# A change to a kernel

A Trainium2 kernel in raw Bass. Each change is traced through the code before it is run; then its result is given, and at the end why.

## The inputs

From the reference program:

~~~python
D_MODEL = 1024
BATCH = 1
SEQ = 512
DEPTH = 2
CONF_WIDTH = 512
CONF_KERNEL = 31
SC_WIDTH = 512
SC_KERNEL = 3
MLA_HEADS = 8
QK_NOPE = 64
QK_ROPE = 32
V_HEAD = 64
Q_LORA = 384
KV_LORA = 256
MLA_WIDTH = MLA_HEADS * V_HEAD
ROPE_THETA = 10000.0
Q_BLOCK = 128
N_BRANCH = 3
LN_EPS = 1e-5
RMS_EPS = 1e-6
DEEPNORM_ALPHA = (2 * DEPTH) ** 0.25
DEEPNORM_BETA = (8 * DEPTH) ** -0.25
ADA_SCALE = 0.5
IN_SIZES = (2 * CONF_WIDTH, CONF_WIDTH, 3 * SC_WIDTH, SC_WIDTH, Q_LORA, KV_LORA, QK_ROPE, MLA_WIDTH, N_BRANCH * D_MODEL)
D_IN = 2 * CONF_WIDTH + CONF_WIDTH + 3 * SC_WIDTH + SC_WIDTH + Q_LORA + KV_LORA + QK_ROPE + MLA_WIDTH + N_BRANCH * D_MODEL
CTX_LEN = 256
GRID_W = 64
N_MIXERS = 2
EXPAND = 2
D_INNER = EXPAND * D_MODEL
MLSTM_HEADS = 4
MLSTM_HEAD_DIM = D_INNER // MLSTM_HEADS
CHUNK = 64
CONV_K = 3
FOURIER_GROUPS = 8
FOURIER_GROUP_DIM = D_INNER // FOURIER_GROUPS
N_MLSTM_LAYERS = (DEPTH + 1) // 2
N_FOURIER_LAYERS = DEPTH // 2
EPS = 1e-6
H = MLSTM_HEADS
def setup_inputs(seed=0):
    out = dict(first_inputs(seed))
    for name, value in second_inputs(seed + 1).items():
        if name != "x":
            out[name + "_2"] = value
    return out
def setup_inputs(seed=0):
    import zlib
    import numpy as np
    out = dict(_drawn_inputs(seed))
    spreads = {}
    factors = {'b_ada': 8.0,
     'conv_a_w': 2.808,
     'conv_a_b': 8.0,
     'ln_a_g': 8.0,
     'ln_a_b': 8.0,
     'q_norm_g': 8.0,
     'kv_norm_g': 8.0,
     'w_uq': 8.0,
     'w_ukv': 4.372,
     'w_c_out': 4.558,
     'm_conv_b_2': 3.446,
     'm_b_i_2': 8.0}
    for name, (base, spread) in spreads.items():
        noise = np.random.default_rng([zlib.crc32(name.encode()), seed]).standard_normal(out[name].shape)
        drawn = base * np.exp(spread * noise) if base else spread * noise
        out[name] = __import__('jax').numpy.asarray(drawn.astype(out[name].dtype))
    for name, factor in factors.items():
        out[name] = (out[name] * factor).astype(out[name].dtype)
    return out
~~~

## The kernel

This version passes the check below. Parts that the changes do not touch are left out, as marked.

~~~python
from contextlib import ExitStack
import numpy as np
import concourse.bass as bass
from concourse import mybir
F32 = mybir.dt.float32
F32R = mybir.dt.float32r
I32 = mybir.dt.int32
ACT = mybir.ActivationFunctionType
ALU = mybir.AluOpType
AX = mybir.AxisListType.X
D = 1024
KT = D // 128
S = 512
L1 = 2
# ... lines 15 to 23 left out
CTX = 256
SEQ = CTX + S
# ... lines 26 to 28 left out
MH = 4
DH = E2 // MH
NC = DH // 128
FG = 8
FD = E2 // FG
# ... lines 34 to 36 left out
RING = 3
U_TMP = (0, 1, 3)
ADA_PARTS = 3 * D // S
PER_LAYER = 87
# ... lines 41 to 44 left out
NBLOCKS = BASE_F + 32 + 16
# ... lines 46 to 50 left out
for _l in range(L1):
# ... lines 52 to 64 left out
class Count:
# ... lines 66 to 73 left out
    def also(self, *label):
        assert label not in self.at, label
        self.at[label] = self.n
    def when(self, *label):
        return self.known[label] if self.known is not None else 1
def program(nc, io, known):
    ctx = ExitStack()
    with ctx:
# ... lines 82 to 88 left out
        KB = 1024
# ... lines 90 to 135 left out
        banks = [ctx.enter_context(nc.psum_tensor(f"bank{i}", [128, 512], F32)) for i in range(8)]
        x_park = nc.dram_tensor("x_park", [KT, 128, S], F32, kind="Internal").ap()
        pe_done, act_done, dve_done = sem("pe_done"), sem("act_done"), sem("dve_done")
# ... lines 139 to 149 left out
        kH, kL = at(124 * KB, [128, NC, SEQ], F32R), at(136 * KB, [128, NC, SEQ], F32R)
        qH, qL = at(148 * KB, [128, NC, S], F32R), at(156 * KB, [128, NC, S], F32R)
        qcH, qcL = at(164 * KB, [128, CTX], F32R), at(165 * KB, [128, CTX], F32R)
        xm_f = [at((166 + 3 * i) * KB, [128, SEQ]) for i in range(2)]
# ... lines 154 to 193 left out
        xm_park = nc.dram_tensor("xm_park", [MH, NC, 128, SEQ], F32, kind="Internal").ap()
        xc_park = nc.dram_tensor("xc_park", [MH, NC, 128, S], F32, kind="Internal").ap()
        s_park = nc.dram_tensor("s_park", [MH, 4, 128, SEQ], F32, kind="Internal").ap()
        ctx_landed, dft_landed, mask_landed = sem("ctx_landed"), sem("dft_landed"), sem("mask_landed")
        xm_parked, xc_parked = ([sem(f"{n}_parked{i}") for i in range(2)] for n in ("xm", "xc"))
        s_parked, xc_low = sem("s_parked"), sem("xc_low")
        xm_back, xc_back, s_back = sem("xm_back"), sem("xc_back"), sem("s_back")
        A_ORDER = [("x", 0, 0), ("gates", 0), ("x", 0, 1), ("x", 0, 2), ("x", 0, 3)]
        for h in range(MH):
            A_ORDER += [("x", h + 1, 0)] if h + 1 < MH else []
            A_ORDER += [("q", h, 0), ("q", h, 1), ("k", h, 0), ("k", h, 1)]
            A_ORDER += [("gates", h + 1)] + [("x", h + 1, c) for c in (1, 2, 3)] if h + 1 < MH else []
        AB = {key: BASE_A + i for i, key in enumerate(A_ORDER)}
        def B_Z(h): return BASE_B + PER_HEAD_B * h
        def B_W(h): return BASE_B + PER_HEAD_B * h + 8
        def B_FU(g): return BASE_F + (4 * g - 2 if g else 0)
# ... lines 210 to 215 stand in the diff
        cp, ca, cd = (Count(known and known[i]) for i in range(3))
        p, a, d = cp.mark, ca.mark, cd.mark
        P, A, Dn = cp.when, ca.when, cd.when
        def V(name, l=0, j=0, n=1):
# ... lines 220 to 239 left out
        def _(sp):
# ... lines 241 to 260 left out
            for l in range(L1):
                groups = ADA_PARTS // 2 - (l == L1 - 1)
                with sp.Fori(0, groups) as i:
                    load_two_groups(i, l)
                if l == L1 - 1:
                    load_two_groups(groups, l, ahead=0)
                last = PER_LAYER if l == 0 else NBLOCKS - PER_LAYER - RING
                with sp.Fori(24, last // RING) as i:
# ... lines 269 to 271 left out
        def _(pool):
# ... lines 273 to 279 left out
            for b in range(BASE_A, BASE_B):
                low_part(b, b % RING)
                for h in range(MH):
# ... lines 283 to 291 left out
        def _(act):
            split = [0]
            def split_to(n):
                while split[0] < min(n, NBLOCKS):
# ... lines 296 to 299 left out
                    act.activation(w_hi[b % RING][:], w_raw[b % RING][:], ACT.Copy).then_inc(weights_hi, 1)
# ... lines 301 to 315 left out
            def layer_out(l, j):
                act.wait_ge(dve_done, Dn(l, "x_norm", j))
                act.activation(x[:, j, :], x[:, j, :], ACT.Identity, bias=V("ln_b", l, j), scale=V("ln_g", l, j))\
                    .then_inc(act_done, a(l, "y", j))
            def u_high(l, j):
# ... lines 321 to 323 left out
                act.activation(uH[:, j, :], tmp[U_TMP[j % 3]][:], ACT.Copy).then_inc(act_done, a(l, "uH", j))
            def norm_squares(tiles, js, cols, label, tmp=tmp, ready=None):
                for j in js:
                    if ready:
                        act.wait_ge(*ready(j))
                    if j >= 2:
                        act.wait_ge(pe_done, P(*label, "sq", j - 2))
                    act.activation(tmp[j % 2][:, 0:cols], tiles[:, j, :], ACT.Square).then_inc(act_done, a(*label, "sq", j))
# ... lines 332 to 338 left out
            for l in range(L1):
                for j in range(KT):
                    if l:
                        layer_out(l - 1, j)
# ... lines 343 to 351 left out
                def evac(dst, bank, label, step, func=ACT.Copy, **kw):
# ... lines 353 to 356 left out
                def square(dst, src, label, j, free):
                    if free is not None:
                        act.wait_ge(pe_done, P(*free))
                    act.wait_ge(act_done, A(l, label, j))
                    act.activation(dst, src, ACT.Square).then_inc(act_done, a(l, label + "_sq", j))
# ... lines 362 to 371 left out
                for j in range(3):
                    act.wait_ge(dve_done, Dn(l, "qn", j))
                    act.activation(qnH[:, j, :], q_lat[:, j, :], ACT.Copy).then_inc(act_done, a(l, "qnH", j))
# ... lines 375 to 378 left out
                for j in range(2):
                    act.wait_ge(dve_done, Dn(l, "kn", j))
                    act.activation(knH[:, j, :], kv_lat[:, j, :], ACT.Copy).then_inc(act_done, a(l, "knH", j))
# ... lines 382 to 400 left out
                def probs_unit():
# ... lines 402 to 407 left out
                    act.activation(prob_t[:, u % 2, 0:n], banks[5][:, 0:n], ACT.Copy).then_inc(act_done, a(l, "probs_t", u))
# ... lines 409 to 430 left out
                for j in range(NA):
                    for k, name in enumerate(("xb", "gc", "gb", "bg")):
                        def mid(j=j, k=k, name=name):
                            act.wait_ge(pe_done, P(l, name, j))
                            if name == "xb":
                                if j:
                                    act.wait_ge(dve_done, Dn(l, "bc", j - 1))
                                act.activation(tmp[2][:], banks[k % 2][:], ACT.Copy).then_inc(act_done, a(l, "xb", j))
# ... lines 439 to 447 left out
                    act.activation(bH[:, j, :], tmp[1][:], ACT.Copy).then_inc(act_done, a(l, "bH", j))
# ... lines 449 to 458 left out
                for j in range(NA):
# ... lines 460 to 469 left out
                    act.activation(cH[:, j, :], tmp[1][:], ACT.Copy, scale=0.5).then_inc(act_done, a(l, "cH", j))
                def merge_gate(j, k):
                    q, c = divmod(j, 2)
# ... lines 473 to 500 left out
                for j in range(NA):
                    act.wait_ge(dve_done, Dn(l, "a_out", j))
                    act.activation(aH[:, j, :], a_acc[:, j, :], ACT.Copy, scale=0.25).then_inc(act_done, a(l, "aH", j))
                    if j:
                        merge_gate(1, j - 1)
                for q in range(4):
# ... lines 507 to 510 left out
                    for c in range(2):
# ... lines 512 to 516 left out
                        act.activation(mH[:, j, :], sig[3 * c][:], ACT.Copy, scale=0.5).then_inc(act_done, a(l, "mH", j))
                for j in range(KT):
# ... lines 519 to 523 left out
                    act.activation(tmp[j % 2][:], banks[j % 2][:], ACT.Copy, scale=ada[:, l, 2 * KT + j:2 * KT + j + 1])\
                        .then_inc(act_done, a(l, "wo", j))
                    split_to(B_O(l) + j + 1 + RING)
                    if j == 0:
# ... lines 528 to 530 left out
                        for i in range(KT):
                            src = io["x"][i] if l == 0 else x_park[i]
                            act.dma_start(x_old[:, i, :], src).then_inc(x_back, 16)
                    if l < L1 - 1:
# ... lines 535 to 541 left out
                    if 1 <= j <= 3:
                        norm_squares(ctx_x, range(3 * j - 3, min(3 * j, KT)), CTX, ("nc",), ctx_tmp)
# ... lines 544 to 546 left out
                        norm_high(cH2, i, CTX, ada[:, 3, i:i + 1], ("nc",), ctx_tmp)
                for j in range(KT):
                    act.wait_ge(dve_done, Dn(l, "x_cent", j))
                    if j >= 2:
                        act.wait_ge(pe_done, P(l, "x_sq", j - 2))
# ... lines 552 to 560 stand in the diff
            xms = [0]
            def xm_evac(h, c):
                n = xms[0]
                b = xm_f[c % 2]
                act.wait_ge(pe_done, P("xm", h, c))
                if h and c == 1:
                    act.wait_ge(s_parked, 64 * h)
                if n >= 2:
                    act.wait_ge(xm_parked[c % 2], 16 * (n // 2))
                    act.wait_ge(dve_done, Dn("xmL", *divmod(n - 2, NC)))
                act.activation(b[:, CTX:], banks[c % 2][:], ACT.Copy).then_inc(act_done, a("xm_l", h, c))
                act.activation(b[:, 0:CTX], banks[2 + c % 2][:, 0:CTX], ACT.Copy).then_inc(act_done, a("xm", h, c))
                act.wait_ge(act_done, A("xm", h, c))
                act.dma_start(xm_park[h, c], b[:]).then_inc(xm_parked[c % 2], 16)
                split_to(AB["x", h, c] + 1 + RING)
                if n:
# ... lines 577 to 605 stand in the diff
                    if h or e:
                        act.wait_ge(pe_done, P("gate_q", *divmod(NC * h + e - 1, NC)))
                        act.wait_ge(dve_done, Dn("qcL", *divmod(NC * h + e - 1, NC)))
# ... lines 609 to 614 stand in the diff
                    act.activation(kH[:, e, 0:CTX], banks[2 + e % 2][:, 0:CTX], ACT.Copy, scale=DH ** -0.5).then_inc(act_done, a("kcH", h, e))
                    if e % 2:
                        split_to(AB["k", h, e // 2] + 1 + RING)
                for i in range(4):
                    act.wait_ge(pe_done, P("scores", h, i))
                    if i:
                        act.wait_ge(s_parked, 16 * (4 * h + i))
# ... lines 622 to 638 stand in the diff
                act.activation(g_z[32:40, lo:hi], bank[96:104, 0:hi - lo], ACT.Copy).then_inc(act_done, a("g_low", lo))
            act.wait_ge(dve_done, Dn("g_abs"))
            act.activation(g_e[0:8, :], g_e[0:8, :], ACT.Exp).then_inc(act_done, a("g_exp"))
            act.wait_ge(act_done, A("g_exp"))
            act.activation(g_e[0:8, :], g_e[0:8, :], ACT.Ln, bias=ones[0:8, 0:1]).then_inc(act_done, a("g_ln"))
# ... lines 644 to 651 left out
            for i in range(2):
                act.wait_ge(xm_parked[i], 8 * NC * MH)
                act.wait_ge(xc_parked[i], 8 * NC * MH)
            act.wait_ge(s_parked, 64 * MH)
# ... lines 656 to 659 left out
            for h in range(MH):
# ... lines 661 to 664 left out
                for k in range(2):
                    act.wait_ge(pe_done, P("g_row", h, k))
                    act.activation(g_row[:, k, CTX:], banks[4 + k][:], ACT.Copy).then_inc(act_done, a())
                    act.activation(g_row[:, k, 0:CTX], banks[2 + k][:, 0:CTX], ACT.Copy).then_inc(act_done, a("g_row", h, k))
                def weights_dir(i):
# ... lines 670 to 679 left out
                    ca.also("w_dir", h, i)
                def values(tiles):
                    for t in tiles:
# ... lines 683 to 685 left out
                        act.activation(vH[:, t, :], banks[V_BANK[t]][:], ACT.Copy).then_inc(act_done, a("vH", h, t))
                def o_tanh(i):
                    act.wait_ge(pe_done, P("o", h, i))
                    act.wait_ge(dve_done, Dn("ya", *divmod(NC * h + i - 1, NC)) if h or i else Dn("m_cols"))
# ... lines 690 to 695 left out
                def turned(i):
                    act.wait_ge(pe_done, P("p_t", h, i))
                    if h or i:
                        act.wait_ge(pe_done, P("pv", *divmod(4 * h + i - 1, 4)))
                    act.activation(ptH[:, 0:CTX], banks[2][:, 0:CTX], ACT.Copy).then_inc(act_done, a())
                    act.activation(ptH[:, CTX:], banks[3][:], ACT.Copy).then_inc(act_done, a("ptH", h, i))
                def y_high(c):
# ... lines 703 to 705 left out
                    act.activation(yH[:, c, :], t2[2 + c % 2][:], ACT.Copy, scale=0.25).then_inc(act_done, a("yH", h, c))
# ... lines 707 to 724 left out
                if h + 1 < MH:
# ... lines 726 to 732 left out
                if h + 1 < MH:
# ... lines 734 to 738 left out
            norm_squares(x, range(KT), S, ("n1",), ready=lambda j: (dve_done, Dn("x2", MH - 1, j)))
# ... lines 740 to 745 left out
            act.activation(dft1H[:].rearrange("p k c -> p (k c)"), d_raw[:, 0:512], ACT.Copy).then_inc(act_done, a())
            act.activation(dft2H[:].rearrange("p k c -> p (k c)"), d_raw[:, 512:], ACT.Copy).then_inc(act_done, a("dftH"))
            def fu_evac(g):
                for c in range(2):
# ... lines 750 to 752 left out
                    act.activation(f_uH[:, c, :], banks[c][:], ACT.Copy).then_inc(act_done, a("f_uH", g, c))
                    split_to(B_FU(g) + c + 1 + RING)
            def fy_evac(g):
                for t in range(4):
# ... lines 757 to 759 left out
                    act.activation(f_yH[:, t, :], banks[F_BANK[t % 3]][:, 0:256], ACT.Copy).then_inc(act_done, a("f_yH", g, t))
            def fz_evac(g):
# ... lines 762 to 764 left out
                act.activation(f_b[:], banks[5][:, 0:HP], ACT.Copy, scale=V("not_first")).then_inc(act_done, a("f_b", g))
# ... lines 766 to 771 left out
                for c in range(2):
                    act.wait_ge(dve_done, Dn("fy", g, c))
                    act.activation(fyH[:, 2 * g + c, :], f_s[c][:], ACT.Copy, scale=0.5).then_inc(act_done, a("fyH", g, c))
# ... lines 775 to 785 left out
            norm_squares(x, range(KT), S, ("nf",), (f_s[0], f_s[1], f_rstd), ready=lambda j: (dve_done, Dn("x3", j)))
# ... lines 787 to 792 left out
        def _(dve):
            def wd(*label):
                dve.wait_ge(dve_done, Dn(*label) if label else cd.n)
            def wa(*label):
                dve.wait_ge(act_done, A(*label))
            def wp(*label):
                dve.wait_ge(pe_done, P(*label))
            def low(dst, src, hi, *label):
                dve.tensor_tensor(dst, src, hi.bitcast(F32), ALU.subtract).then_inc(dve_done, d(*label))
            def twice_sigmoid_times(dst, tanh, by, *label):
                dve.scalar_tensor_tensor(dst, tanh, 1.0, by, ALU.add, ALU.mult).then_inc(dve_done, d(*label))
            def low_of(scale, dst, src, hi, *label):
                dve.scalar_tensor_tensor(dst, src, scale, hi.bitcast(F32), ALU.mult, ALU.subtract).then_inc(dve_done, d(*label))
# ... lines 806 to 839 left out
            def first_ada_part(part):
# ... lines 841 to 846 left out
                for k in range(KT):
                    src, c = ada_first[4 * part + k // 2][:, k % 2, :], c_act[:, k, 0:1]
                    if k == 0:
                        dve.tensor_scalar(acc[:], src, c, None, ALU.mult).then_inc(dve_done, d())
                    else:
                        wd()
                        dve.scalar_tensor_tensor(acc[:], src, c, acc[:], ALU.mult, ALU.add).then_inc(dve_done, d())
                cd.also("ada_first", part)
            def ada_out(row, bias, first, n, at=0):
                dve.tensor_tensor(ada[:, row, first:first + n], banks[7][:, at + first:at + first + n],
                                  V("b_ada", bias, first, n), ALU.add).then_inc(dve_done, d())
            made = [0]
            def products(block):
                l, at = divmod(block, PER_LAYER)
                while made[0] < 16 * ADA_PARTS * (l + 1):
# ... lines 862 to 867 left out
                    acc, src, c = ada_acc[g % 2][which], ada_raw[k % 2], c_act[:, tile, col:col + 1]
                    dve.wait_ge(ada_landed[k % 2], 16 * (k // 2 + 1))
                    if tile == 0:
                        dve.wait_ge(ada_taken, 4 + 6 * l + g - 1)
                        dve.tensor_scalar(acc[:], src[:], c, None, ALU.mult).then_inc(ada_sums, 1)
                    else:
                        dve.wait_ge(ada_sums, made[0] - (l and 1))
                        dve.scalar_tensor_tensor(acc[:], src[:], c, acc[:], ALU.mult, ALU.add).then_inc(ada_sums, 1)
# ... lines 876 to 906 left out
            for l in range(L1):
# ... lines 908 to 975 left out
                unit, conv = [0], [0]
# ... lines 977 to 1005 left out
                def conv_a(n):
                    while n and conv[0] < conv_ready[0] * TAPS_A:
                        j, k = conv[0] // TAPS_A, conv[0] % TAPS_A
                        src = a_pad[:, j, k:k + S]
                        if k == 0:
                            wd()
                            dve.tensor_scalar(a_acc[:, j, :], src, V("conv_a_w", l, j * TAPS_A), V("conv_a_b", l, j),
                                              ALU.mult, ALU.add).then_inc(dve_done, d(l, "tap", j, 0))
                        else:
                            wd(l, "tap", j, k - 1)
                            dve.scalar_tensor_tensor(a_acc[:, j, :], src, V("conv_a_w", l, j * TAPS_A + k), a_acc[:, j, :],
                                                     ALU.mult, ALU.add).then_inc(dve_done, d(l, "tap", j, k))
                        conv[0] += 1
# ... lines 1019 to 1042 left out
                for j in range(NA):
# ... lines 1044 to 1071 left out
                    def mid(j=j):
# ... lines 1073 to 1076 left out
                        cd.also(l, "bsilu", j)
# ... lines 1078 to 1089 left out
                assert conv[0] == NA * TAPS_A
                for j in range(NA):
# ... lines 1092 to 1096 left out
                    cd.also(l, "csilu", j)
# ... lines 1098 to 1139 left out
                for which, (bias, _, row) in enumerate(ADA_PAIR[l]):
                    ada_out(row, bias, 0, 3 * KT, 3 * KT * which)
                cd.also("ada_out", l)
                dve.wait_ge(x_back, 16 * KT * (l + 1))
                for j in range(KT):
# ... lines 1145 to 1147 left out
                    if l == L1 - 1 and j == 5:
# ... lines 1149 to 1151 left out
                    if l == L1 - 1 and j == 6:
# ... lines 1153 to 1161 left out
            for j in range(KT):
                x_norm(L1 - 1, j)
            norm_scales(2, 0)
            norm_recip(S, ("n0",))
            norm_parts(x, uH, uL, range(KT), S, lambda j: ada[:, 2, j:j + 1], ("n0",))
            wd()
            dve.memset(grid_pad[:], 0.0).then_inc(dve_done, d())
            dve.memset(line_pad[:], 0.0).then_inc(dve_done, d())
            dve.memset(gate_w[:].bitcast(F32), 0.0).then_inc(dve_done, d("frames"))
# ... lines 1171 to 1196 stand in the diff
            def spread_gates(h):
                b = AB["gates", h]
                dve.wait_ge(weights_lo, b + 1)
                if h:
                    wp("gate_k", h - 1, NC - 1)
                wd()
                for n, src in enumerate((w_hi[b % RING], w_lo[b % RING])):
                    v = src[:, 0:12 * 16].bitcast(F32).rearrange("p (t g) -> p t g", g=16)
                    for k in range(2):
                        o = 64 * n + 32 * k
                        dve.tensor_copy(gate_w[:, :, o:o + 8], v[:, :, 8 * k:8 * k + 8]).then_inc(dve_done, d())
                cd.also("gate_w", h)
# ... lines 1209 to 1241 stand in the diff
                                         ALU.add, ALU.add).then_inc(dve_done, d())
                dve.scalar_tensor_tensor(g_z[0:8, lo:hi], bank[32:40, 0:hi - lo], V("m_b_f")[32:40, :], g_z[32:40, lo:hi],
                                         ALU.add, ALU.add).then_inc(dve_done, d())
            wd()
# ... lines 1246 to 1254 left out
            for k in range(2):
                for op, src, dst in ((ALU.add, g_lf, g_F[k]), (ALU.max, None, g_M[k])):
                    if op is ALU.max:
                        wd()
                        G = g_G if k == 0 else g_Mb
                        dve.tensor_tensor(G[0:8, :], g_in[0:8, :], g_F[k][0:8, :], ALU.subtract).then_inc(dve_done, d())
                        src = G
                        wd()
                    last = 0.0
                    for s_v, o_v, one in zip(spans(k, src), spans(k, dst), (g_one[0:8, 0:CTX], g_one[0:8, CTX:])):
                        dve.tensor_tensor_scan(o_v, one, s_v, last, ALU.mult, op).then_inc(dve_done, d())
                        wd()
                        last = dst[0:8, CTX - 1:CTX] if k == 0 else dst[0:8, 0:1]
# ... lines 1268 to 1276 left out
            def diag(h, i):
# ... lines 1278 to 1280 left out
                for k, m in enumerate((mask, mask_b)):
                    dve.tensor_tensor(w_dir[:, k, d0:d0 + 128], g_row[:, k, d0:d0 + 128], m[:], ALU.add).then_inc(dve_done, d())
                cd.also("w_diag", h, i)
            def weigh(h, i):
# ... lines 1285 to 1288 left out
                for n, (k, lo, hi) in enumerate(((0, 0, d1), (1, 0, CTX), (1, d0, SEQ))):
# ... lines 1290 to 1302 left out
                if h or i:
                    wp("p_t", *divmod(4 * h + i - 1, 4))
# ... lines 1305 to 1311 left out
                cd.also("p_sum", h, i)
            for h in range(MH):
# ... lines 1314 to 1443 left out
        def _(pe):
            def product(out, wh, wl, xh, xl, start, stop):
                pe.matmul(out, wh, xh, start=start, stop=False)
                pe.matmul(out, wh, xl, start=False, stop=False)
                return pe.matmul(out, wl, xh, start=False, stop=stop)
# ... lines 1449 to 1466 left out
            def first_chunks(out, b, labels, ready):
                for k in range(KT):
                    pe.wait_ge(dve_done, ready(k))
# ... lines 1470 to 1505 left out
            for l in range(L1):
# ... lines 1507 to 1621 left out
                for j in range(NA):
                    for k, name in enumerate(("xb", "gc", "gb", "bg")):
# ... lines 1624 to 1650 left out
                def merge(jj, k):
                    n = 3 * jj + k
                    b = B_Y(l) + 9 * (jj // 2) + 3 * (jj % 2) + k
                    pe.wait_ge(*((act_done, A(l, "mg", *divmod(n - 2, 3))) if n >= 2 else (dve_done, Dn(l, "csilu_", 2 + n))))
# ... lines 1655 to 1661 left out
                cp.also(l, "a_mean")
# ... lines 1663 to 1669 left out
                for q in range(4):
# ... lines 1671 to 1674 left out
                    for c in range(2):
                        jj = 2 * q + c
                        for k in range(3):
# ... lines 1678 to 1684 left out
                            if n >= 5:
                                pe.wait_ge(dve_done, Dn(l, "gy", *divmod(n - 5, 3)))
# ... lines 1687 to 1691 left out
                for j in range(KT):
# ... lines 1693 to 1695 left out
                    if l == L1 - 1 and 2 <= j <= 4:
# ... lines 1697 to 1702 left out
                cp.also(l, "x_mean")
# ... lines 1704 to 1706 left out
            norm_sums(range(KT), S, ("n0",))
            def pair(b, slots, lat, con, bank, label, free, end):
                for f in free:
                    pe.wait_ge(*f)
                pe.wait_ge(weights_lo, b + 1)
                for n, s in enumerate(slots):
                    wh, wl = w_at(b, s)
                    first, last = n == 0, n == len(slots) - 1
                    product(banks[bank][:], wh, wl, *lat(n), first, last)
                    mm = product(banks[2 + bank][:, 0:CTX], wh, wl, *con(n), first, last)
                mm.then_inc(pe_done, p(*label))
                if end:
                    cp.also("block", b)
            def gate(kt, lat, con, label, free):
                for f in free:
                    pe.wait_ge(*f)
                first, last = gates_n[0] == 0, gates_n[0] == 3 * NC * MH - 1
                w = gate_w[:, kt, :]
                for n in range(2):
                    pe.matmul(banks[7][:], w, lat[n], start=(first and n == 0), stop=(last and n == 1))
                    mm = pe.matmul(banks[6][:, 0:CTX], w, con[n], start=(first and n == 0), stop=(last and n == 1))
# ... lines 1728 to 1731 left out
            def xm(h, c):
                n = xs[0]
                free = []
                if n >= 2:
                    free = [(act_done, A("xm", *divmod(n - 2, NC)))]
                if h and c < 2:
                    free = [(dve_done, Dn("kL", h - 1, 2 + c, 1)) if c else (act_done, A("xm", h - 1, 2))]
# ... lines 1739 to 1745 stand in the diff
                xs[0] += 1
            def gate_x(h, c):
                free = [(dve_done, Dn("xmL", h, c))]
                if c == 0:
                    free.append((dve_done, Dn("gate_w", h)))
                gate(GV + c, (xmH[:, CTX:], xmL[:, CTX:]), (xmH[:, 0:CTX], xmL[:, 0:CTX]), ("gate_x", h, c), free)
                if c == 0:
                    cp.also("block", AB["gates", h])
            def gate_q(h, e):
                gate(GQ + e, (qH[:, e, :], qL[:, e, :]), (qcH[:], qcL[:]), ("gate_q", h, e), [(dve_done, Dn("qcL", h, e))])
            def gate_k(h, e):
                gate(GK + e, (kH[:, e, CTX:], kL[:, e, CTX:]), (kH[:, e, 0:CTX], kL[:, e, 0:CTX]), ("gate_k", h, e),
                     [(dve_done, Dn("kL", h, e, 1))])
            def projected(name, h, e, free):
                xcl = lambda k: (xcH[:, k, CTX:], xcL[:, k, CTX:])
                xcc = lambda k: (xcH[:, k, 0:CTX], xcL[:, k, 0:CTX])
                pair(AB[name, h, e // 2], [4 * (e % 2) + k for k in range(NC)], xcl, xcc, e % 2, (name, h, e), free, e % 2 == 1)
            for k in range(KT):
                pe.wait_ge(dve_done, Dn("n0", "uL", k))
                for c in range(2):
                    if k == 0:
                        pe.wait_ge(weights_lo, AB["x", 0, c] + 1)
                    product(banks[c][:], *w_at(AB["x", 0, c], k), uH[:, k, :], uL[:, k, :], k == 0, k == KT - 1)
            pe.wait_ge(dve_done, Dn("nc", "uL", KT - 1))
            for c in range(2):
                for k in range(KT):
                    mm = product(banks[2 + c][:, 0:CTX], *w_at(AB["x", 0, c], k), cH2[:, k, :], cL2[:, k, :], k == 0, k == KT - 1)
                mm.then_inc(pe_done, p("xm", 0, c))
                cp.also("block", AB["x", 0, c])
                xs[0] += 1
            gate_x(0, 0)
            for c in (2, 3):
                xm(0, c)
                gate_x(0, c - 1)
            for h in range(MH):
                if h + 1 < MH:
                    xm(h + 1, 0)
                gate_x(h, NC - 1)
                b = AB["q", h, 0]
                pe.wait_ge(act_done, A("xm", h + 1, 0) if h + 1 < MH else A("xm", h, 2))
                for k in range(NC):
                    pe.wait_ge(xc_low, NC * h + k + 1)
                    for e in range(2):
                        if k == e == 0:
                            pe.wait_ge(weights_lo, b + 1)
                        if k == 0 and e:
                            pe.wait_ge(act_done, A("xm", h, 3))
                        w = w_at(b, 4 * e + k)
                        product(banks[e][:], *w, xcH[:, k, CTX:], xcL[:, k, CTX:], k == 0, k == NC - 1)
                        mm = product(banks[2 + e][:, 0:CTX], *w, xcH[:, k, 0:CTX], xcL[:, k, 0:CTX], k == 0, k == NC - 1)
                        if k == NC - 1:
                            mm.then_inc(pe_done, p("q", h, e))
                cp.also("block", b)
# ... lines 1799 to 1802 left out
                for e in range(NC):
                    projected("k", h, e, [(dve_done, Dn("kL", h, e - 2, 1) if e >= 2 else Dn("qcL", h, 2 + e))])
                    if e == 0:
                        gate_q(h, NC - 1)
                    else:
# ... lines 1808 to 1819 stand in the diff
                    for c in (1, 2, 3):
                        xm(h + 1, c)
                        if c > 1:
                            gate_x(h + 1, c - 1)
            cp.also("gates")
            def o_chunk(h, i):
# ... lines 1826 to 1832 stand in the diff
                    pe.wait_ge(dve_done, Dn("z_gate", h, i - 1) if i else Dn("x2", h - 1, 5))
                u_chunk(banks[1], B_Z(h) + 2 * i + 1, ("z", h, i))
            o_chunk(0, 0)
            pe.wait_ge(dve_done, Dn("g_G"))
            for i in range(4):
                for k, rows in enumerate(g_M + g_m):
# ... lines 1839 to 1841 left out
            for h in range(MH):
                def values(tiles):
                    for t in tiles:
                        if t >= 4:
                            pe.wait_ge(dve_done, Dn("vL", h, t - 4))
                        elif t >= 2:
                            pe.wait_ge(act_done, A("g_row", h, 1))
                        elif h:
# ... lines 1850 to 1860 left out
                def weighted_values(i):
                    pe.wait_ge(dve_done, Dn("ptL", h, i))
                    pe.wait_ge(dve_done, Dn("h_c", h, i - 2) if i >= 2 else Dn("vL", h, 5))
                    for t in range(6):
                        mm = product(banks[4 + i % 2][:], ptH[:, 128 * t:128 * (t + 1)], ptL[:, 128 * t:128 * (t + 1)],
# ... lines 1866 to 1903 left out
                for c in range(NC):
                    pe.wait_ge(dve_done, Dn("yL", h, c))
                    for j in range(4):
# ... lines 1907 to 1912 left out
                        mm = product(banks[W_BANK[j]][:], wh, wl, yH[:, c, :], yL[:, c, :], c == 0, c == NC - 1)
                        if c == NC - 1:
                            mm.then_inc(pe_done, p("out", h, j))
                            if j % 2:
                                cp.also("block", b)
# ... lines 1918 to 1927 left out
            def st1(g):
                pe.wait_ge(dve_done, Dn("f_uL", g, 1))
                for t in range(4):
                    if g or t >= 3:
                        pe.wait_ge(dve_done, Dn("f_yYL", g, 0) if t == 3 else Dn("f_yYL", g - 1, 3 if t == 0 else t))
                    for k in range(2):
                        mm = product(banks[F_BANK[t % 3]][:, 0:256], f_uH[:, k, 128 * t:128 * (t + 1)], f_uL[:, k, 128 * t:128 * (t + 1)],
                                     dft1H[:, k, :], dft1L[:, k, :], k == 0, k == 1)
                    mm.then_inc(pe_done, p("st1", g, t))
            def st2(g):
# ... lines 1938 to 1940 left out
                for bank, part, table in ((4, 0, 0), (5, 1, 4), (6, 1, 0)):
                    for t in range(4):
                        mm = product(banks[bank][:, 0:HP], f_yH[:, t, 128 * part:128 * (part + 1)], f_yL[:, t, 128 * part:128 * (part + 1)],
# ... lines 1944 to 1968 left out
    return cp.at, ca.at, cd.at
# ... lines 1970 to 1974 left out
def block_of(tiles):
    b = np.zeros((128, BLK), np.float32)
    for i, t in enumerate(tiles):
        b[:, i * 128:(i + 1) * 128] = t
    return b
def layer_blocks(g, l):
# ... lines 1981 to 1983 left out
    part = {n: w[:, off[i]:off[i + 1]] for i, n in enumerate(("a", "ag", "b", "bg", "q", "kv", "kr", "cg", "mg"))}
# ... lines 1985 to 2042 left out
def second_blocks(g):
    w = g["m_w_in_2"][0]
    xm, o, z = (tiles_of(w[:, i * E2:(i + 1) * E2]) for i in range(3))
# ... lines 2046 to 2068 left out
    order = np.concatenate([np.r_[0:128, 128, 255:128:-1] + FD * q for q in range(FG)])
# ... lines 2070 to 2115 left out
def kernel(**inputs):
# ... lines 2117 to 2119 left out
    def build(known):
        nc = bacc.Bacc("TRN2", target_bir_lowering=False, num_devices=1)
        io = {n: nc.dram_tensor(n, a.shape, mybir.dt.from_np(a.dtype), kind="ExternalInput").ap() for n, a in arrays.items()}
        io["out"] = nc.dram_tensor("out", (KT, 128, S), F32, kind="ExternalOutput").ap()
# ... lines 2124 to 2128 left out
~~~

## The check

Each version is built for the chip and then run in the instruction-level simulator with its race detector on. The run must end, and the outputs must be finite and agree with the reference within bounds. A version can fail by a data race, a semaphore race, a deadlock, NaN or inf, wrong values, a read of memory that it has not written, or a refusal by the build. The simulator fills memory that was never written with NaN and refuses most reads of bytes that still belong to an earlier tile. The race detector takes semaphore waits and drains, with what follows from them, as order. Queue order serves between TensorE's matmuls and transposes, except in the row-tile case below; on another engine it does not order a compute instruction's write after an earlier compute instruction's read, whatever the distance. It also counts as data races, when nothing orders them, two engines on one PSUM bank and 32-partition quadrant, reads included; two matmuls from different row tiles of one tiling mode into one bank and quadrant; and two Pool instructions in which different Q7 cores both read or both write the same 16 partitions, the cores being counted from each operand's start partition. A wait on an engine's compute instruction covers its earlier compute instructions. Most reads of SBUF or PSUM bytes last written under another tensor's name are refused, padding included.

## Change 1, to the kernel above

~~~diff
--- before.py
+++ after.py
@@ -210,6 +210,7 @@
         def B_FZ(g): return BASE_F + 4 * g + (4 if g + 1 < FG else 2)
         B_FO = BASE_F + 4 * FG
         F_BANK = (2, 3, 7)
+        S_BANK = ((4, 5), (0, 2))
         V_BANK = (6, 7, 2, 3, 6, 7)
         W_BANK = (0, 1, 6, 7)
         GQ, GK, GV = 0, NC, 2 * NC
@@ -552,9 +553,11 @@
                     act.activation(tmp[j % 2][:], x[:, j, :], ACT.Square).then_inc(act_done, a(l, "x_sq", j))
                 act.wait_ge(pe_done, P(l, "x_sq", KT - 1))
                 act.activation(tmp[2][:], banks[3][:], ACT.Sqrt, bias=eps_ln[:], scale=1.0 / D).then_inc(act_done, a(l, "x_std"))
-            for j in range(KT):
-                layer_out(L1 - 1, j)
-            norm_squares(x, range(KT), S, ("n0",), ready=lambda j: (act_done, A(L1 - 1, "y", j)))
+            for j in range(KT + 1):
+                if j < KT:
+                    layer_out(L1 - 1, j)
+                if j:
+                    norm_squares(x, [j - 1], S, ("n0",), ready=lambda j: (act_done, A(L1 - 1, "y", j)))
             norm_std(S, KT, ("n0",))
             for j in range(KT):
                 norm_high(uH, j, S, ada[:, 2, j:j + 1], ("n0",))
@@ -577,29 +580,40 @@
                     act.wait_ge(pe_done, P("gate_x", *divmod(n - 1, NC)))
                     act.wait_ge(dve_done, Dn("xmL", *divmod(n - 1, NC)))
                 act.activation(xmH[:], b[:], ACT.Copy).then_inc(act_done, a("xmH", h, c))
+                xms[0] += 1
+            def pads(h, c):
+                n, b = NC * h + c, xm_f[c % 2]
                 act.wait_ge(dve_done, Dn("conv", *divmod(n - 1, NC)) if n else Dn("frames"))
                 act.activation(grid_pad[:, 1:GR + 1, 1:GW + 1], b[:, CTX:].rearrange("p (r w) -> p r w", w=GW), ACT.Copy)\
                     .then_inc(act_done, a())
                 act.activation(line_pad[:, 1:CTX + 1], b[:, 0:CTX], ACT.Copy).then_inc(act_done, a("pads", h, c))
-                xms[0] += 1
-            def xc_evac(h, c):
+            def xc_tanh(h, c):
                 act.wait_ge(dve_done, Dn("conv", h, c))
                 act.activation(c_sig[:], c_acc[c % 2][:], ACT.Tanh).then_inc(act_done, a("c_tanh", h, c))
+            def xc_high(h, c):
                 act.wait_ge(dve_done, Dn("xc", h, c))
                 act.dma_start(xc_park[h, c], c_acc[c % 2][:, CTX:]).then_inc(xc_parked[c % 2], 16)
                 if h:
                     act.wait_ge(pe_done, P("k", h - 1, NC - 1))
                 act.activation(xcH[:, c, :], c_acc[c % 2][:], ACT.Copy).then_inc(act_done, a("xcH", h, c))
-            xm_evac(0, 0)
+            def next_tile(h, c, before):
+                xm_evac(h, c)
+                if before:
+                    xc_tanh(*before)
+                pads(h, c)
+                if before:
+                    xc_high(*before)
+            next_tile(0, 0, None)
             act.wait_ge(dve_done, Dn("gate_w", 0))
             split_to(AB["gates", 0] + 1 + RING - 1)
-            xc_evac(0, 0)
             for c in (1, 2, 3):
-                xm_evac(0, c)
-                xc_evac(0, c)
+                next_tile(0, c, (0, c - 1))
             for h in range(MH):
                 if h + 1 < MH:
-                    xm_evac(h + 1, 0)
+                    next_tile(h + 1, 0, (h, NC - 1))
+                else:
+                    xc_tanh(h, NC - 1)
+                    xc_high(h, NC - 1)
                 for e in range(NC):
                     act.wait_ge(pe_done, P("q", h, e))
                     act.activation(qH[:, e, :], banks[e % 2][:], ACT.Copy).then_inc(act_done, a("qH", h, e))
@@ -609,6 +623,8 @@
                     act.activation(qcH[:], banks[2 + e % 2][:, 0:CTX], ACT.Copy).then_inc(act_done, a("qcH", h, e))
                     if e % 2:
                         split_to(AB["q", h, e // 2] + 1 + RING)
+                if h + 1 < MH:
+                    xc_tanh(h + 1, 0)
                 for e in range(NC):
                     act.wait_ge(pe_done, P("k", h, e))
                     act.activation(kH[:, e, CTX:], banks[e % 2][:], ACT.Copy, scale=DH ** -0.5).then_inc(act_done, a("kH", h, e))
@@ -622,17 +638,17 @@
                     else:
                         act.wait_ge(xm_parked[1], 32 * (h + 1))
                         act.wait_ge(dve_done, Dn("xmL", h, NC - 1))
-                    act.activation(xm_f[1][:, CTX:], banks[4][:], ACT.Copy).then_inc(act_done, a("s_l", h, i))
-                    act.activation(xm_f[1][:, 0:CTX], banks[5][:, 0:CTX], ACT.Copy).then_inc(act_done, a("s", h, i))
+                    latents, context = S_BANK[i % 2]
+                    act.activation(xm_f[1][:, CTX:], banks[latents][:], ACT.Copy).then_inc(act_done, a("s_l", h, i))
+                    act.activation(xm_f[1][:, 0:CTX], banks[context][:, 0:CTX], ACT.Copy).then_inc(act_done, a("s", h, i))
                     act.wait_ge(act_done, A("s", h, i))
                     act.dma_start(s_park[h, i], xm_f[1][:]).then_inc(s_parked, 16)
                 if h + 1 < MH:
-                    xc_evac(h + 1, 0)
+                    xc_high(h + 1, 0)
                     act.wait_ge(pe_done, P("block", AB["gates", h + 1]))
                     split_to(AB["gates", h + 1] + 1 + RING)
                     for c in (1, 2, 3):
-                        xm_evac(h + 1, c)
-                        xc_evac(h + 1, c)
+                        next_tile(h + 1, c, (h + 1, c - 1) if c > 1 else None)
             act.wait_ge(pe_done, P("gates"))
             for bank, lo, hi in ((banks[6], 0, CTX), (banks[7], CTX, SEQ)):
                 act.activation(g_in[0:8, lo:hi], bank[64:72, 0:hi - lo], ACT.Copy).then_inc(act_done, a())
@@ -1171,26 +1187,29 @@
             def xm_parts(h, c):
                 wa("xmH", h, c)
                 low(xmL[:], xm_f[c % 2][:], xmH[:], "xmL", h, c)
-            def conv(h, c):
+            def conv(h, c, first=0, last=12):
                 w = lambda k: V("m_conv_w", 0, 9 * (NC * h + c) + k)
                 bias = V("m_conv_b", 0, NC * h + c)
                 acc = c_acc[c % 2]
                 grid = acc[:, CTX:].rearrange("p (r w) -> p r w", w=GW)
                 line = acc[:, 0:CTX]
                 n = NC * h + c
-                if n >= 2:
+                if n >= 2 and first == 0:
                     dve.wait_ge(xc_low, n - 1)
                     dve.wait_ge(xc_parked[c % 2], 16 * (n // 2))
-                wa("pads", h, c)
+                if first == 0:
+                    wa("pads", h, c)
                 steps = [(grid, grid_pad[:, ky:ky + GR, kx:kx + GW], 3 * ky + kx) for ky in range(3) for kx in range(3)]
                 line_steps = [(line, line_pad[:, kx:kx + CTX], 3 + kx) for kx in range(3)]
-                for n, (out, src, k) in enumerate(line_steps[:1] + steps[:3] + line_steps[1:2] + steps[3:6] + line_steps[2:] + steps[6:]):
+                order = line_steps[:1] + steps[:3] + line_steps[1:2] + steps[3:6] + line_steps[2:] + steps[6:]
+                for out, src, k in order[first:last]:
                     if out is line and k == 3 or out is grid and k == 0:
                         dve.tensor_scalar(out, src, w(k), bias, ALU.mult, ALU.add).then_inc(dve_done, d())
                     else:
                         wd()
                         dve.scalar_tensor_tensor(out, src, w(k), out, ALU.mult, ALU.add).then_inc(dve_done, d())
-                cd.also("conv", h, c)
+                if last == len(order):
+                    cd.also("conv", h, c)
             def xc_parts(h, c):
                 wa("c_tanh", h, c)
                 twice_sigmoid_times(c_acc[c % 2][:], c_sig[:], c_acc[c % 2][:], "xc", h, c)
@@ -1209,33 +1228,37 @@
             wd()
             xm_parts(0, 0)
             spread_gates(0)
-            conv(0, 0)
-            xc_parts(0, 0)
-            for c in (1, 2, 3):
-                xm_parts(0, c)
+            for c in range(NC):
                 conv(0, c)
-                xc_parts(0, c)
+                if c + 1 < NC:
+                    xm_parts(0, c + 1)
+                    xc_parts(0, c)
             for h in range(MH):
                 if h + 1 < MH:
                     xm_parts(h + 1, 0)
+                xc_parts(h, NC - 1)
                 for e in range(NC):
                     wa("qH", h, e)
                     low(qL[:, e, :], banks[e % 2][:], qH[:, e, :], "qL", h, e)
                     wa("qcH", h, e)
                     low(qcL[:], banks[2 + e % 2][:, 0:CTX], qcH[:], "qcL", h, e)
+                    if h + 1 < MH:
+                        conv(h + 1, 0, 3 * e, 3 * e + 3)
                 for e in range(NC):
                     wa("kcH", h, e)
                     for k, (bank, lo, hi) in enumerate(((banks[e % 2], CTX, SEQ), (banks[2 + e % 2], 0, CTX))):
                         dve.scalar_tensor_tensor(kL[:, e, lo:hi], bank[:, 0:hi - lo], DH ** -0.5, kH[:, e, lo:hi].bitcast(F32),
                                                  ALU.mult, ALU.subtract).then_inc(dve_done, d("kL", h, e, k))
+                    if e == 0 and h + 1 < MH:
+                        xc_parts(h + 1, 0)
                 if h + 1 < MH:
                     spread_gates(h + 1)
-                    conv(h + 1, 0)
-                    xc_parts(h + 1, 0)
+                    xm_parts(h + 1, 1)
                     for c in (1, 2, 3):
-                        xm_parts(h + 1, c)
                         conv(h + 1, c)
-                        xc_parts(h + 1, c)
+                        if c < 3:
+                            xm_parts(h + 1, c + 1)
+                            xc_parts(h + 1, c)
             for bank, lo, hi in ((banks[6], 0, CTX), (banks[7], CTX, SEQ)):
                 wa("g_low", lo)
                 dve.scalar_tensor_tensor(g_in[0:8, lo:hi], bank[0:8, 0:hi - lo], V("m_b_i")[0:8, :], g_in[0:8, lo:hi],
@@ -1739,7 +1762,7 @@
                 if h and c == 2:
                     free = [(dve_done, Dn("kL", h - 1, 2, 1)), (dve_done, Dn("kL", h - 1, 3, 1))]
                 if h and c == 2:
-                    free.append((act_done, A("xm", h, 0)))
+                    free += [(act_done, A("xm", h, 0)), (act_done, A("s", h - 1, 3))]
                 b = AB["x", h, c]
                 pair(b, range(KT), lambda k: (uH[:, k, :], uL[:, k, :]), lambda k: (cH2[:, k, :], cL2[:, k, :]),
                      c % 2, ("xm", h, c), free, True)
@@ -1808,12 +1831,17 @@
                         gate_k(h, e - 1)
                 gate_k(h, NC - 1)
                 for i in range(4):
-                    if h or i:
-                        pe.wait_ge(act_done, A("s", *divmod(4 * h + i - 1, 4)))
+                    latents, context = S_BANK[i % 2]
+                    if i >= 2:
+                        pe.wait_ge(act_done, A("s", h, i - 2))
+                    elif i:
+                        pe.wait_ge(dve_done, Dn("kL", h, 2, 1))
+                    elif h:
+                        pe.wait_ge(act_done, A("s", h - 1, 2))
                     for k in range(NC):
                         qh, ql = qH[:, k, 128 * i:128 * (i + 1)], qL[:, k, 128 * i:128 * (i + 1)]
-                        product(banks[4][:], qh, ql, kH[:, k, CTX:], kL[:, k, CTX:], k == 0, k == NC - 1)
-                        mm = product(banks[5][:, 0:CTX], qh, ql, kH[:, k, 0:CTX], kL[:, k, 0:CTX], k == 0, k == NC - 1)
+                        product(banks[latents][:], qh, ql, kH[:, k, CTX:], kL[:, k, CTX:], k == 0, k == NC - 1)
+                        mm = product(banks[context][:, 0:CTX], qh, ql, kH[:, k, 0:CTX], kL[:, k, 0:CTX], k == 0, k == NC - 1)
                     mm.then_inc(pe_done, p("scores", h, i))
                 if h + 1 < MH:
                     gate_x(h + 1, 0)
@@ -1826,7 +1854,7 @@
                 if h or i:
                     pe.wait_ge(*((act_done, A("o", h, i - 1)) if i else (dve_done, Dn("x2", h - 1, 4))))
                 else:
-                    pe.wait_ge(dve_done, Dn("kL", MH - 1, 3, 1))
+                    pe.wait_ge(act_done, A("s", MH - 1, 3))
                 u_chunk(banks[0], B_Z(h) + 2 * i, ("o", h, i))
             def z_chunk(h, i):
                 if h or i:
~~~

### Trace

1. Hunks in order.
   - `S_BANK = ((4, 5), (0, 2))` is new.
   - ACT, n0 norm: `layer_out(j)` alternates with the square of tile j-1 into tmp[(j-1)%2].
   - ACT: `xm_evac` loses the pad copies to `pads`. `xc_evac` becomes `xc_tanh` and `xc_high`. `next_tile` orders them. Touched: xm_f, grid_pad, line_pad, c_sig, c_acc, xcH.
   - ACT: `xc_tanh(h+1,0)` sits between the q and k copies, and `xc_high(h+1,0)` follows the scores. Score copies alternate between banks 4/5 and 0/2.
   - DVE: `conv` takes a slice. conv(h+1,0) runs as four slices of three between the q low parts, and xc_parts and xm_parts are reordered.
   - PE: xm(h,2) additionally waits for s(h-1,3). Scores waits are rewritten. o_chunk(0,0) waits for s(3,3) instead of kL(3,3,1).

2. n0 norm. ACT now writes tmp[0] after y(1) is issued, while DVE may be on a later x_norm. Is tmp[0] or tmp[1] still in use? Their last readers are the x_sq matmuls, and ACT has passed `pe.wait P(l,"x_sq",KT-1)`. x[:, j-1] is covered by `ready`, which waits for y(j-1). For j>=2 the square waits for PE sq(j-2), and PE needs no later y for that. Labels are marked once each, j=0..7. The body of `x_norm` is left out, so whether it reads tmp[0] or tmp[1] is unseen. The printed std goes to tmp[2].

3. xm_f reuse on ACT. xm_evac(n) overwrites what pads(n-2) read on the same engine, and queue order does not cover that. For (0,2): ACT has passed xc_tanh(0,0), which waits for conv(0,0), and DVE's conv passed `wa("pads",0,0)`. For (h+1,2): pads(h+1,1) waited for conv(h+1,0), which follows pads(h+1,0). For (h+1,1), buffer 1 last held scores: `s_parked` 64(h+1) closes it. For s(h,0), the pads(h,3) read is behind conv(h,3), waited by xc_tanh(h,3). The xmH read is closed by xmL(n-2), and the parking DMA by xm_parked.

4. Pad frames. pads(n) waits for conv(n-1), whose mark now falls only when `last == len(order)`. The list is 3+9=12 steps. The slices 0:3, 3:6, 6:9 and 9:12 cover it, with one mark at e=3. conv(0,0) has default bounds and waits for pads(0,0), issued within next_tile(0,0,None). The frames memset is waited at n=0.

5. Slices. The starts are index 0 (line k=3) and index 1 (grid k=0), both in slice 0. Every other step has `wd()`, which waits for the full cd.n, so the interposed qcL changes nothing. The old loop shadowed n, but only after its last use.

6. c_acc. conv(h+1,0), n=4h+4, writes c_acc[0] after xc_low >= 4h+3, which covers tile (h,2), and xc_parked[0] >= 16(2h+2). That DMA was issued after xc(h,2), so DVE's own earlier write is also covered. xc_parts(h,3) works on c_acc[1]. conv(h+1,1), n=4h+5, needs xc_low 4h+4 and xc_parked[1] 16(2h+2), which is the tile (h,3) transfer. Each DMA of one parity is issued only after a wait for its predecessor, so no two share a count in flight.

7. c_sig. Does xc_tanh(n) overwrite it before DVE's xc(n-1) reads it? xc_high(n-1) waits for xc(n-1) and precedes xc_tanh(n) everywhere. In particular xc_high(h,3) precedes xc_tanh(h+1,0), and xc_high(h+1,0) precedes xc_tanh(h+1,1).

8. xcH. Moving only the tanh before the k copies matters: xcH[:,0] is still read by k(h). The write stays in xc_high(h+1,0), after the scores and the wait for `P("k", h, 3)`. DVE's early xc writes only c_acc[0].

9. Cycles, middle head.
   - DVE xm_parts(h+1,0) needs ACT xmH(h+1,0). That needs PE xm(h+1,0) and gate_x(h,3), which need xmL(h,3), already done.
   - Then xc_parts(h,3) needs c_tanh, whose conv(h,3) is earlier on DVE. xc_high(h,3) follows, Pool makes xcL, and PE runs q.
   - After q, ACT waits for conv(h+1,0), which DVE finishes after qcL(h,3) with no further ACT demand. PE's k(0) needs only qcL(h,2).
   - DVE xc_parts(h+1,0) after kL(0) needs a tanh issued before kH(0).
   - After k: spread_gates, gate_x(h+1,0), xm(h+1,1), ACT next_tile(h+1,1,None), DVE xm_parts(h+1,1), conv(h+1,1). ACT evacuates tile 2, tanh 1, pads 2, and then waits for xc(1), which DVE does after xmL(2). No circle.
   - h=0: evac(0,1) needs gate_x(0,0), which needs gate_w(0) and xmL(0,0), both before conv(0,0).
   - h=3: the else branch issues xc_tanh and xc_high, and DVE calls xc_parts(3,3).

10. Pool. For c=1 and c=2, xc_high(h,c) now follows xm_evac(h,c+1), which needs the low part of block x(h,c+1). Would Pool put xcL(h,c) ahead of that block? Those lines are left out. xm_evac's split_to runs before the move and reaches three blocks on, so the high parts are supplied. This remains open as the one possible deadlock.

11. Score banks. i=0: banks 4/5 were last read by s(h-1,2), which is waited. i=1: banks 0/2 were last read by kL(h,2), waited with index 1 (the context half), which covers half 0 and the ACT copies before it. i=2 waits for s(h,0), and i=3 for s(h,1). "s" is the second copy of each pair, so its wait covers s_l. ACT reads the same S_BANK entry.

12. Next users. xm(h+1,1) takes banks 1/3, closed by kL(h,3,1). xm(h+1,2) takes 0/2, closed by the added s(h,3). xm(h+2,0) then needs only xm(h+1,2) evacuated. gate_x(h+1,0) is on 6/7. Disjoint banks satisfy the rule in the Trainium skill's "PSUM — Partial Sum Buffer" that two engines may not meet in one bank and quadrant.

13. o_chunk(0,0) drops the kL(3,3,1) wait. z_chunk(0,0) takes bank 1 with no wait of its own, so who guards it? gate_k(3,3), earlier on PE, waits for `Dn("kL", h, e, 1)` with e=3, so bank 1 and bank 3 are free. The g_row matmuls into 2..5 follow the s(3,3) wait, which also covers s(3,2).

14. Weighing. No printed line leaves a race or a cycle. The riskiest new access is the scores in banks 0/2. It is closed before by `Dn("kL", h, 2, 1)` and after by `A("s", h - 1, 3)` in xm and by o_chunk's wait. The remaining risk is Pool's unseen order and the unseen x_norm. The forecast is a pass.

Verdict before the run: it passes the check (chance of passing: 82 in 100).

### Result

The version passed the check.

## Why change 1 passed

A near version failed with a data race:

~~~text
PsumBankConflict: PSUM bank conflict (core 0): Activation READ(bank0) and the earlier PE WRITE(bank0) both use PSUM bank 0, partitions 0-31, and nothing orders them: the earlier instruction is PE instruction #6951 and engine Activation is only synchronized with PE instructions through #6946.
Prior Instruction I-17914 :  PE Matmult out=[dt.float32@bank0_set:[[512, 128], [1, 512]]] in=[dt.float32r@t3_32768_51_set+512:[[4096, 128], [1, 512]], dt.float32r@t7_61440_55_set+128:[[1024, 128], [1, 128]]] start_tensor_calc=False stop_tensor_calc=False tile_size=(128, 128) tile_position=(0, 0) 
[cut]
~~~

From that version to this one:

~~~diff
--- before.py
+++ after.py
@@ -1855,5 +1855,5 @@
                     pe.wait_ge(*((act_done, A("o", h, i - 1)) if i else (dve_done, Dn("x2", h - 1, 4))))
                 else:
-                    pe.wait_ge(dve_done, Dn("kL", MH - 1, 3, 1))
+                    pe.wait_ge(act_done, A("s", MH - 1, 3))
                 u_chunk(banks[0], B_Z(h) + 2 * i, ("o", h, i))
             def z_chunk(h, i):
~~~

Moving every second scores pair to `S_BANK[1]`, banks 0 and 2, makes the end of the last head the delicate place. `s_l(3,3)` is read from bank 0 by ACT, and the next PE writer of bank 0 is `o_chunk(0, 0)`. In heads 0 to 2 the next writer of these banks after the scores is `xm(h + 1, 2)`, which now waits for `A("s", h - 1, 3)`, there named by its own h. After head 3 no xm follows, so on bank 0 `pe.wait_ge(act_done, A("s", MH - 1, 3))` carries the order alone.

The near version kept `Dn("kL", MH - 1, 3, 1)`. That wait finishes before the scores are even issued, since `gate_k(3, 3)` already needs it, so it says nothing about the later ACT read. The message reports ACT reading bank 0 against PE #6951, with ACT ordered only up to #6946. The 512-column output and the moving operand with row 4096 (KT × S = 8 × 512) fit the `u_chunk` product into bank 0. The labels are not named, so the pair is likely `s_l(3,3)` against `o(0,0)`.

The deciding rule is in the message and in the Trainium skill's "PSUM — Partial Sum Buffer": two engines may not be unordered on one bank and quadrant. Before the change scores used banks 4 and 5, so the kL wait was enough.

On a chip. No chip run of this version is shown, and a pass in the simulator leaves that open.

The trace in hindsight. The forecast was right. Steps 11 to 13 decided it; step 13 names the changed `o_chunk` wait, and step 14 ranks banks 0/2 as the riskiest access.
Step 9, "needs only qcL(h,2)", is false: `pair` also has `pe.wait_ge(weights_lo, b + 1)`.
Step 12, "needs only xm(h+1,2) evacuated", is false for the same reason.
Step 2 rested on the left-out `x_norm` and `norm_sums`, step 10 on the left-out Pool order, and the g_row destinations in step 13 on left-out PE lines. The pass settles the doubts of steps 2 and 10 for the simulator only.

To carry over. When results move into PSUM banks shared with other phases, find the next writer of each bank after the last loop trip as well as inside the loop, and check that its wait covers the new reader.
